# A change to a kernel

A Trainium2 kernel in Tile for eight cores. Each change is traced through the code before it is run; then its result is given, and at the end why.

## The inputs

From the reference program:

~~~python
D_MODEL = 2048
BATCH = 1
SEQ = 256
DEPTH = 1
GRID_W = 64
CTX_LEN = 256
EPS = 1e-6
MLA_HEADS = 8
MLA_NOPE = 128
MLA_ROPE = 64
MLA_V = 128
MLA_Q_RANK = 512
MLA_KV_RANK = 512
MLA_SCALE = (MLA_NOPE + MLA_ROPE) ** -0.5
ROPE_BASE = 10000.0
NA_HEADS = 4
NA_HEAD_DIM = 128
NA_KH = 8
NA_KW = 16
NA_SCALE = NA_HEAD_DIM ** -0.5
FN_GROUPS = 4
FN_CH = 128
MLA_WIDTH = MLA_HEADS * MLA_V
NA_WIDTH = NA_HEADS * NA_HEAD_DIM
FN_WIDTH = FN_GROUPS * FN_CH
MIX_WIDTH = MLA_WIDTH + NA_WIDTH + FN_WIDTH
IN_SPLITS = (MLA_Q_RANK, MLA_KV_RANK, MLA_ROPE, NA_WIDTH, NA_WIDTH, NA_WIDTH, FN_WIDTH)
IN_COLS = sum(IN_SPLITS)
D_FF = 5632
CONV_W = 3
Q_BLOCK = 128
kernel_name = 'hybrid_mla_natten_fnet_convffn_prefix'
_drawn_inputs = setup_float32
def setup_float32(seed: int = 0) -> dict:
    key = jax.random.key(0)
    ks = jax.random.split(key, 24)
    D = D_MODEL
    def nrm(k, shape, scale):
        return jax.random.normal(k, shape, jnp.float32) * scale
    return {
        'x': nrm(ks[0], (BATCH, SEQ, D), 1.0),
        'c': nrm(ks[1], (BATCH, D), 1.0),
        'ctx': nrm(ks[2], (BATCH, CTX_LEN, D), 1.0),
        'c_ctx': nrm(ks[3], (D,), 1.0),
        'w_mod': nrm(ks[4], (DEPTH, D, 6 * D), D ** -0.5),
        'b_mod': nrm(ks[5], (DEPTH, 6 * D), 0.02),
        'g_attn': 1.0 + nrm(ks[6], (DEPTH, D), 0.02),
        'g_ffn': 1.0 + nrm(ks[7], (DEPTH, D), 0.02),
        'w_in': nrm(ks[8], (DEPTH, D, IN_COLS), D ** -0.5),
        'g_q': 1.0 + nrm(ks[9], (DEPTH, MLA_Q_RANK), 0.02),
        'w_uq': nrm(ks[10], (DEPTH, MLA_Q_RANK, MLA_HEADS * (MLA_NOPE + MLA_ROPE)), MLA_Q_RANK ** -0.5),
        'g_kv': 1.0 + nrm(ks[11], (DEPTH, MLA_KV_RANK), 0.02),
        'w_ukv': nrm(ks[12], (DEPTH, MLA_KV_RANK, MLA_HEADS * (MLA_NOPE + MLA_V)), MLA_KV_RANK ** -0.5),
        'na_rpb': nrm(ks[13], (DEPTH, NA_HEADS, 2 * NA_KH - 1, 2 * NA_KW - 1), 0.1),
        'w_fnet': nrm(ks[14], (DEPTH, FN_GROUPS, FN_CH, FN_CH), FN_CH ** -0.5),
        'w_out': nrm(ks[15], (DEPTH, MIX_WIDTH, D), MIX_WIDTH ** -0.5),
        'w_up': nrm(ks[16], (DEPTH, D, 2 * D_FF), D ** -0.5),
        'conv_w': nrm(ks[17], (DEPTH, CONV_W, 2 * D_FF), CONV_W ** -0.5),
        'conv_b': nrm(ks[18], (DEPTH, 2 * D_FF), 0.02),
        'w_down': nrm(ks[19], (DEPTH, D_FF, D), D_FF ** -0.5),
        'g_final': 1.0 + nrm(ks[20], (D,), 0.02),
    }
def setup_float32(seed=0):
    import zlib
    import numpy as np
    out = dict(_drawn_inputs(seed))
    spreads = {}
    factors = {'g_attn': 8.0,
     'g_ffn': 3.832,
     'g_q': 8.0,
     'g_kv': 8.0,
     'na_rpb': 8.0,
     'conv_b': 4.87,
     'g_final': 2.891}
    for name, (base, spread) in spreads.items():
        noise = np.random.default_rng([zlib.crc32(name.encode()), seed]).standard_normal(out[name].shape)
        drawn = base * np.exp(spread * noise) if base else spread * noise
        out[name] = __import__('jax').numpy.asarray(drawn.astype(out[name].dtype))
    for name, factor in factors.items():
        out[name] = (out[name] * factor).astype(out[name].dtype)
    return out
def setup_inputs():
    return {k: jnp.asarray(v).astype(jnp.bfloat16) for k, v in setup_float32(0).items()}
~~~

## The kernel

This version passes the check below.

~~~python
import math
import numpy as np
import ml_dtypes
import concourse.bass as bass
from concourse import mybir
from concourse.libnrt import PhysicalAddress, get_dma_mask_from_physical, logical_to_physical_core_id
BF = mybir.dt.bfloat16
F32 = mybir.dt.float32
HF = mybir.dt.float16
U16 = mybir.dt.uint16
ACT = mybir.ActivationFunctionType
OP = mybir.AluOpType
AX = mybir.AxisListType
EPS = 1e-6
MLA_SCALE = (128 + 64) ** -0.5
NA_SCALE = 128 ** -0.5
CORES = ("core_a", "core_b", "hbm")
GROUPS = [list(range(8))]
NEG = -1e30
def input_shard_spec():
    return {
        "x": (None, None, CORES),
        "ctx": (None, None, CORES),
        "w_out": (None, None, CORES),
        "w_down": (None, None, CORES),
        "w_uq": (None, None, CORES),
        "w_ukv": (None, None, CORES),
    }
def _constants():
    n = np.arange(128)
    ang = 2 * np.pi * np.outer(n, n) / 128
    w = np.arange(64)
    cs = np.clip(w - 8, 0, 48)
    kc = np.arange(64)
    mask = np.where((kc[None] >= cs[:, None]) & (kc[None] < cs[:, None] + 16), 0.0, NEG)
    mask = np.concatenate([mask, mask], 0)
    J = np.zeros((128, 128))
    for j in range(31):
        J[j, 78 - j] = 1.0
    big = np.concatenate([np.eye(128), np.cos(ang), np.sin(ang), mask, J], 1)
    l = np.arange(256)
    a2 = 2 * np.pi * np.outer(l, l) / 256
    s = 1.0 / math.sqrt(256 * 128)
    C = (np.cos(a2) * s).reshape(2, 128, 2, 128)
    S = (-np.sin(a2) * s).reshape(2, 128, 2, 128)
    dft = np.stack([C, S], 0)
    dft = dft.transpose(3, 2, 0, 1, 4).reshape(2, 128, 512)
    f = 10000.0 ** (-np.arange(16) / 16.0)
    pos = np.arange(256)
    ar = (pos // 64)[:, None] * f
    ac = (pos % 64)[:, None] * f
    Ct = np.concatenate([np.cos(ar), np.cos(ar), np.cos(ac), np.cos(ac)], 1)
    St = np.concatenate([-np.sin(ar), np.sin(ar), -np.sin(ac), np.sin(ac)], 1)
    rope = np.stack([Ct, St], 0).reshape(2, 2, 128, 64).transpose(2, 0, 1, 3).reshape(128, 256)
    own = np.zeros((8, 64, 2, 64))
    own[4:, :, 0] = 1.0
    own[:4, :, 0] = Ct.reshape(4, 64, 64)
    own[:4, :, 1] = St.reshape(4, 64, 64)
    b = ml_dtypes.bfloat16
    return big.astype(b), np.ascontiguousarray(dft).astype(b), rope.astype(np.float32), own.reshape(512, 128).astype(np.float32)
def kernel(tc, ins, outs):
    nc = tc.nc
    out = outs[0]
    c_big, c_dft, c_rope, c_own = _constants()
    t_big = nc.inline_tensor(c_big, name="c_big")
    t_dft = nc.inline_tensor(c_dft, name="c_dft")
    t_rope = nc.inline_tensor(c_rope, name="c_rope")
    t_own = nc.inline_tensor(c_own, name="c_own")
    V, A, T, G, SP = nc.vector, nc.scalar, nc.tensor, nc.gpsimd, nc.sync
    sync_dep = mybir.DependencyInfo(mybir.DependencyClass.Sync, mybir.DependencyReason.DATA)
    with tc.sbuf_pool(name="ov", bufs=1) as ov, tc.sbuf_pool(name="wt", bufs=1) as wp, tc.sbuf_pool(name="sb", bufs=1) as sb, \
            tc.psum_pool(name="ps", bufs=8) as pp, \
            tc.manual_schedule(engines={mybir.EngineType.PE, mybir.EngineType.DVE, mybir.EngineType.Activation, mybir.EngineType.SP, mybir.EngineType.Pool}):
        def psum(dt=F32):
            return pp.tile([128, 512 if dt == F32 else 1024], dt, tag="bank", name="bank")
        def st(shape, dt, name):
            return sb.tile(shape, dt, name=name)
        stream = []
        def wdma(out_ap, in_ap, after=None, ahead=1150000):
            d = SP.dma_start(out=out_ap, in_=in_ap)
            if after is not None:
                tc.add_manual_dep(d.ins, after.ins.name, sync_dep, reason="exchange first")
            run = in_ap.shape[-1] * 2
            size = 2 * math.prod(in_ap.shape) * (1 if run >= 512 else 2)
            total = 0
            for prev, n in reversed(stream):
                total += n
                if total >= ahead:
                    tc.add_manual_dep(d.ins, prev.ins.name, sync_dep, reason="stream depth")
                    break
            stream.append((d, size))
            return d
        dummy = st([128, 1], F32, "dummy")
        V.memset(dummy[:], 0.0)
        def preload(func, in_ap):
            A.activation(out=dummy[0:in_ap.shape[0], :], in_=in_ap, func=func, scale=0.0)
        pid = SP.partition_id()
        head = pid // 2
        half = pid % 2
        preload(ACT.Silu, dummy[:])
        xc = ov.tile([128, 4, 256], BF, name="xc", offset=72 * 1024)
        A.dma_start(out=xc[:, 0:2, :], in_=ins["x"][0].rearrange("(t p) c -> p t c", p=128))
        A.dma_start(out=xc[:, 2:4, :], in_=ins["ctx"][0].rearrange("(t p) c -> p t c", p=128))
        cc_raw = st([128, 2, 16], BF, "cc_raw")
        A.dma_start(out=cc_raw[:, 0, :], in_=ins["c"][0].rearrange("(p k) -> p k", p=128))
        A.dma_start(out=cc_raw[:, 1, :], in_=ins["c_ctx"].rearrange("(p k) -> p k", p=128))
        big = st([128, 576], BF, "big")
        G.dma_start(out=big[:], in_=t_big[:, :])
        og = ov.tile([128, 8, 256], HF, name="og", offset=0)
        nfg = ov.tile([128, 2, 8, 128], HF, name="nfg", offset=4 * 1024)
        cg = ov.tile([128, 8, 512], HF, name="cg", offset=8 * 1024)
        cst = st([128, 8, 4], F32, "cst")
        sst = st([128, 8, 4], F32, "sst")
        hT = ov.tile([128, 2, 8, 512], HF, name="hT", offset=16 * 1024 + 256)
        krg = ov.tile([128, 4, 8, 64], HF, name="krg", offset=80 * 1024)
        xg = st([128, 8, 520], U16, "xg")
        kvbA = ov.tile([128, 2, 512], HF, name="kvbA", offset=46 * 1024 + 256)
        kvbB = ov.tile([128, 2, 256], HF, name="kvbB", offset=48 * 1024 + 256)
        def open_block(bufs, n):
            cm = tc.collective(replica_groups=GROUPS, shared_outs=bufs, sems=n)
            return cm, cm.__enter__()
        def bcast(cc, i, dst, src, repeat):
            cc.remote_dma_broadcast_einops(dst, src, remote_sem=cc.sems[i], repeat=repeat)
            cc.wait_inc(cc.sems[i], 16, acquire=[dst])
        blk1, cc1 = open_block([og[:], nfg[:], cg[:], cst[:], sst[:], hT[:], krg[:], xg[:], kvbA[:], kvbB[:]], 12)
        prm = st([112, 128], BF, "prm")
        G.dma_start(out=prm[0:96, :], in_=ins["b_mod"][0].rearrange("(k p) -> k p", p=128))
        G.dma_start(out=prm[96:112, :], in_=ins["g_attn"][0].rearrange("(k p) -> k p", p=128))
        prm3 = st([96, 128], BF, "prm3")
        V.memset(prm3[:], 0.0)
        G.dma_start(out=prm3[0:4, :], in_=ins["g_q"][0].rearrange("(k p) -> k p", p=128))
        G.dma_start(out=prm3[4:8, :], in_=ins["g_kv"][0].rearrange("(k p) -> k p", p=128))
        G.dma_start(out=prm3[8:24, :], in_=ins["g_ffn"][0].rearrange("(k p) -> k p", p=128))
        G.dma_start(out=prm3[32:92, 0:31], in_=ins["na_rpb"][0].rearrange("h a b -> (h a) b"))
        ident, cosc, sinc = big[:, 0:128], big[:, 128:256], big[:, 256:384]
        maskc, J = big[:, 384:448], big[:, 448:576]
        vpid = V.partition_id()
        vhalf = vpid % 2
        tpid = T.partition_id()
        thalf = tpid % 2
        apid = A.partition_id()
        ahalf = apid % 2
        wm = ins["w_mod"][0].rearrange("(p k) (ch c) -> p k ch c", p=128, ch=6)
        wmod = {}
        for ch in (0, 1):
            wmod[ch] = ov.tile([128, 16, 256], BF, name=f"wmod{ch}", offset=(56 + 8 * ch) * 1024)
        for ch in (2, 4, 3, 5):
            wmod[ch] = wp.tile([128, 16, 256], BF, name=f"wmod{ch}", tag="wmodl", bufs=3)
        def ld_mod(ch, after=None):
            for kh in range(2):
                wdma(wmod[ch][:, kh * 8:kh * 8 + 8], wm[:, kh * 8:kh * 8 + 8, ch, bass.ds(pid * 256, 256)], after=after)
        ld_mod(1)
        ld_mod(0)
        wi = ins["w_in"][0].rearrange("(k p) c -> p k c", p=128)
        def w_in_tile(name, off, col, n=128):
            w = ov.tile([128, 16, n], BF, name=name, offset=off)
            def half_load(kh, after=None):
                wdma(w[:, kh * 8:kh * 8 + 8, :], wi[:, kh * 8:kh * 8 + 8, col], after=after)
            return w, half_load
        w_low, ld_low = w_in_tile("w_low", 32 * 1024 + 256, bass.ds(pid * 128, 128))
        w_a, ld_a = w_in_tile("w_a", 36 * 1024 + 256, bass.ds(head * 128 + half * 512 + 1600, 128))
        w_b, ld_b = w_in_tile("w_b", 42 * 1024 + 256, bass.ds(head * 128 + half * 1536 + 1088, 128))
        ld_low(0)
        ld_low(1)
        sqd = ov.tile([128, 4, 256], BF, name="sqd", offset=78 * 1024)
        ssp = st([128, 4], F32, "ssp")
        for tt in (0, 1):
            V.scalar_tensor_tensor(out=sqd[:, tt], in0=xc[:, tt], scalar=1.0, in1=xc[:, tt], op0=OP.mult, op1=OP.mult,
                                   accum_out=ssp[:, tt:tt + 1])
        for tt in (2, 3):
            A.activation(out=sqd[:, tt], in_=xc[:, tt], func=ACT.Square, accum_out=ssp[:, tt:tt + 1])
        cs = st([128, 16, 2], HF, "cs")
        A.activation(out=cs[:].rearrange("p k v -> p v k"), in_=cc_raw[:], func=ACT.Silu)
        preload(ACT.Sqrt, ssp[:, 2:3])
        identh = st([128, 128], HF, "identh")
        V.tensor_copy(identh[:], ident)
        identf = st([128, 128], F32, "identf")
        V.tensor_copy(identf[:], ident)
        onesh = st([128, 128], HF, "onesh")
        V.memset(onesh[:], 1.0)
        onesb = st([1, 128], BF, "onesb")
        V.memset(onesb[:], 1.0)
        onesf = st([128, 128], F32, "onesf")
        V.memset(onesf[:], 1.0)
        epsb = st([128, 1], F32, "epsb")
        V.memset(epsb[:], EPS)
        def rsqrt_mean(dst, ss, n, shape, name):
            sq_ = st(shape, F32, name + "_sq")
            A.activation(out=sq_[:], in_=ss, func=ACT.Sqrt, bias=epsb[0:shape[0], :], scale=1.0 / n)
            V.reciprocal(out=dst, in_=sq_[:])
        bcast(cc1, 0, sst[:], ssp[:], "R p f -> S p R f")
        w_kro = st([128, 2, 64], BF, "w_kro")
        w_uq = wp.tile([128, 4, 192], BF, name="w_uq")
        w_ukv = wp.tile([128, 4, 256], BF, name="w_ukv")
        rope = st([128, 2, 2, 64], F32, "rope")
        def mod_cols(p, chs):
            for ch in chs:
                for t in range(2):
                    i = (ch * 2 + t) * 2
                    for k in range(16):
                        T.matmul(p[:, i:i + 2], lhsT=wmod[ch][:, k, t * 128:t * 128 + 128], rhs=cs[:, k, :],
                                 start=k == 0, stop=k == 15)
        pm1 = psum()
        mod_cols(pm1, (1,))
        pm0 = [psum(), psum()]
        pxt = [psum(HF), psum(HF)]
        def mod0(kh):
            for t in range(2):
                for k in range(kh * 8, kh * 8 + 8):
                    T.matmul(pm0[t][:, 0:2], lhsT=wmod[0][:, k, t * 128:t * 128 + 128], rhs=cs[:, k, :], start=k == 0, stop=k == 15)
        ss0 = st([128, 4], F32, "ss0")
        V.tensor_reduce(out=ss0[:], in_=sst[:].rearrange("p s t -> p t s"), axis=AX.X, op=OP.add)
        rs0 = st([128, 4], F32, "rs0")
        rsqrt_mean(rs0[:], ss0[:], 2048, [128, 4], "rs0")
        pt = psum(BF)
        T.transpose(pt[:, 0:112], prm[:], ident[0:112, 0:112])
        prmT = st([128, 112], F32, "prmT")
        bown = st([128, 6, 2], F32, "bown")
        gao = st([128, 2], F32, "gao")
        mod0(0)
        xn = ov.tile([128, 4, 256], HF, name="xn", offset=74 * 1024)
        for tt in range(4):
            V.tensor_scalar(out=xn[:, tt], in0=xc[:, tt], scalar1=rs0[:, tt:tt + 1], scalar2=None, op0=OP.mult)
        for v in range(2):
            for t in range(2):
                for tt in range(2):
                    T.transpose(pxt[v][:, t * 256 + tt * 128:t * 256 + tt * 128 + 128],
                                xn[:, v * 2 + tt, t * 128:t * 128 + 128], identh[:])
        V.tensor_copy(prmT[:], pt[:, 0:112])
        V.tensor_copy(bown[:], prmT[:, 0:96].rearrange("p (ch k) -> p ch k", ch=6)[:, :, bass.ds(vpid * 2, 2)])
        V.tensor_copy(gao[:], prmT[:, bass.ds(vpid * 2 + 96, 2)])
        m1 = st([128, 2, 2, 2], F32, "m1")
        A1 = st([128, 2, 2], F32, "A1")
        V.tensor_tensor(out=m1[:, 1], in0=pm1[:, 4:8].rearrange("p (t v) -> p t v", t=2),
                        in1=bown[:, 1, :].unsqueeze(2).to_broadcast([128, 2, 2]), op=OP.add)
        V.scalar_tensor_tensor(out=A1[:], in0=m1[:, 1], scalar=1.0, in1=gao[:].unsqueeze(2).to_broadcast([128, 2, 2]),
                               op0=OP.add, op1=OP.mult)
        mod0(1)
        pxr = psum(BF)
        for t in range(2):
            for tt in range(2):
                T.transpose(pxr[:, t * 256 + tt * 128:t * 256 + tt * 128 + 128], xc[:, tt, t * 128:t * 128 + 128], ident)
        xsT = st([128, 2, 256], BF, "xsT")
        for t in range(2):
            V.tensor_scalar(out=m1[:, 0, t], in0=pm0[t][:, 0:2], scalar1=bown[:, 0, t:t + 1], scalar2=None, op0=OP.add)
        hown = ov.tile([128, 2, 512], HF, name="hown", offset=76 * 1024)
        for t in range(2):
            hi = V.tensor_scalar(out=hown[:, t, 0:256], in0=pxt[0][:, t * 256:t * 256 + 256], scalar1=A1[:, t, 0:1],
                                 scalar2=m1[:, 0, t, 0:1], op0=OP.mult, op1=OP.add)
            A.activation(out=hown[:, t, 256:512], in_=pxt[1][:, t * 256:t * 256 + 256], func=ACT.Identity,
                         scale=A1[:, t, 1:2], bias=m1[:, 0, t, 1:2])
            bcast(cc1, 1 + t, hT[:, t], hown[:, t], "R p f -> S p R f")
        A.copy(out=xsT[:].rearrange("p t c -> p (t c)"), in_=pxr[:, 0:512])
        def h_all(k):
            return hT[:, k % 2, k // 2, :]
        def h_x(k):
            return hT[:, k % 2, k // 2, 0:256]
        KS = list(range(0, 16, 2)) + list(range(1, 16, 2))
        def proj(out_, w, rhs):
            for k in KS:
                T.matmul(out_, lhsT=w[:, k, :], rhs=rhs(k), start=k == KS[0], stop=k == KS[-1])
        wdma(w_kro[:], ins["w_in"][0][bass.ds(pid * 256, 256), 1024:1088].rearrange("(t p) c -> p t c", p=128), after=hi)
        wdma(rope[:].rearrange("p a b c -> p (a b c)"), t_rope[:, :])
        wdma(w_ukv[:], ins["w_ukv"][0].rearrange("(k p) c -> p k c", p=128))
        ld_a(0)
        ld_a(1)
        T.transpose(pt[:, 128:224], prm3[:], ident[0:96, 0:96])
        prmT3 = st([128, 96], F32, "prmT3")
        V.tensor_copy(prmT3[:], pt[:, 128:224])
        rpbT = st([31, 5], BF, "rpbT")
        V.tensor_copy(rpbT[:], prmT3[0:31, bass.ds((vpid // 2) * 15 + 38 - vhalf * 2, 5)])
        gown = st([128, 1], F32, "gown")
        V.tensor_copy(gown[:], prmT3[:, bass.ds(vpid, 1)])
        gfo = st([128, 2], F32, "gfo")
        V.tensor_copy(gfo[:], prmT3[:, bass.ds(vpid * 2 + 8, 2)])
        pb = psum()
        pbv = pb[:, 0:320].rearrange("p (k i) -> p k i", i=5)
        def na_bias(lo, hi_):
            for kc in range(lo, hi_):
                T.matmul(pbv[0:64, kc, :], lhsT=J[0:31, 63 - kc:127 - kc], rhs=rpbT[:], start=True, stop=True)
        na_bias(0, 32)
        pw = psum()
        def warm(n):
            for _ in range(n):
                T.matmul(pw[:], lhsT=ident, rhs=big[:, 0:512], start=True, stop=True)
        warm(6)
        pl = [psum(), psum()]
        for k in KS:
            for v in range(2):
                T.matmul(pl[v][:, 0:256], lhsT=w_low[:, k, :], rhs=h_all(k)[:, v * 256:v * 256 + 256], start=k == KS[0], stop=k == KS[-1])
        low = st([128, 512], HF, "low")
        lst = st([128, 4], F32, "lst")
        lowi = V.tensor_scalar(out=low[:, 0:256], in0=pl[0][:, 0:256], scalar1=gown[:], scalar2=None, op0=OP.mult)
        A.mul(out=low[:, 256:512], in_=pl[1][:, 0:256], mul=gown[:])
        lowsq = st([128, 512], HF, "lowsq")
        for v in range(2):
            A.activation(out=lowsq[:, v * 256:v * 256 + 256], in_=pl[v][:, 0:256], func=ACT.Square)
        bcast(cc1, 3, cg[:], low[:], "R p f -> S p R f")
        def rope_nat(dst, pv, tab, t1, t2):
            V.tensor_tensor(out=t1, in0=pv, in1=tab[0], op=OP.mult)
            sv, rv, tv = [z.rearrange("p t (a b c) -> p t a b c", a=2, b=2) for z in (pv, tab[1], t2)]
            for b in range(2):
                V.tensor_tensor(out=tv[:, :, :, b, :], in0=sv[:, :, :, 1 - b, :], in1=rv[:, :, :, b, :], op=OP.mult)
            if dst is not None:
                V.tensor_tensor(out=dst, in0=t1, in1=t2, op=OP.add)
        pkr = psum()
        for tt in range(4):
            for t in range(2):
                T.matmul(pkr[:, tt * 64:tt * 64 + 64], lhsT=hown[:, t, tt * 128:tt * 128 + 128], rhs=w_kro[:, t, :],
                         start=t == 0, stop=t == 1)
        na_bias(32, 64)
        nab = st([128, 4, 64], BF, "nab")
        pst = psum()
        for tt in range(4):
            T.matmul(pst[:, tt:tt + 1], lhsT=lowsq[:, tt * 128:tt * 128 + 128], rhs=onesh[:, 0:1], start=True, stop=True)
        krp = st([128, 4, 64], HF, "krp")
        kt1 = st([128, 2, 2, 64], F32, "kt1")
        pkv = pkr[:, 0:256].rearrange("p (t c) -> p t c", t=4)
        rope_nat(krp[:, 0:2], pkv[:, 0:2], (rope[:, 0], rope[:, 1]), kt1[:, 0], kt1[:, 1])
        V.tensor_copy(krp[:, 2:4], pkv[:, 2:4])
        V.tensor_copy(lst[:], pst[:, 0:4])
        bcast(cc1, 9, cst[:], lst[:], "R p f -> S p R f")
        bcast(cc1, 4, krg[:], krp[:], "R p t f -> S p t R f")
        for rl_ in range(2):
            V.scalar_tensor_tensor(out=nab[rl_ * 64:rl_ * 64 + 64], in0=pbv[0:64, :, 1 - rl_:5 - rl_].rearrange("p k i -> p i k"),
                                   scalar=1.0 / NA_SCALE, in1=maskc[0:64].unsqueeze(1).to_broadcast([64, 4, 64]),
                                   op0=OP.mult, op1=OP.add)
        w_fn = st([128, 128], BF, "w_fn")
        dft = st([128, 2, 2, 128], BF, "dft")
        wdma(w_uq[:], ins["w_uq"][0].rearrange("(k p) c -> p k c", p=128), after=lowi)
        ld_b(0)
        ld_b(1)
        wdma(w_fn[:], ins["w_fnet"][0].rearrange("g c d -> (g c) d")[bass.ds(head * 128, 128), :])
        wdma(dft[:].rearrange("p a b c -> p (a b c)"), t_dft.rearrange("h p f -> (h p) f")[bass.ds(half * 128, 128), :])
        w_out = ov.tile([128, 16, 256], BF, name="w_out", offset=101 * 1024)
        wo = ins["w_out"][0].rearrange("(k p) c -> p k c", p=128)
        for kh in range(2):
            wdma(w_out[:, kh * 8:kh * 8 + 8], wo[:, kh * 8:kh * 8 + 8])
        ld_mod(2)
        ld_mod(4)
        wu = ins["w_up"][0].rearrange("(k p) c -> p k c", p=128)
        w_up = ov.tile([128, 16, 1408], BF, name="w_up", offset=56 * 1024)
        def ld_up(gv, c0, cn, n, after=None):
            for kh in range(n):
                ks = slice(kh * 16 // n, (kh + 1) * 16 // n)
                wdma(w_up[:, ks, gv * 704 + c0:gv * 704 + c0 + cn],
                     wu[:, ks, bass.ds(pid * 704 + gv * 5632 + c0, cn)], after=after)
        def pair_send(i, buf):
            counts = set()
            for arm in tc.SwitchCoreId([mybir.EngineType.Pool]):
                r = arm.logical % 8
                to = logical_to_physical_core_id(arm.logical - r + (r ^ 1), arm.node_id_4, trn_type="TRN2")
                pa = PhysicalAddress.from_phys(to, node_id=arm.node_id_4)
                mask = get_dma_mask_from_physical(int(arm) % 128, to)
                counts.add(bin(mask).count("1"))
                ap = buf[:, r % 2, :]
                cc1.remote_dma(ap, ap, remote_sem=cc1.sems[i], pid=pa.pnc, routing_id=pa.rid, dma_engine_mask=mask)
            (n,) = counts
            cc1.wait_inc(cc1.sems[i], n, acquire=[buf[:]])
        pa = psum()
        def a_mm(lo, hi_):
            for k in KS[lo:hi_]:
                T.matmul(pa[:], lhsT=w_a[:, k, :], rhs=h_all(k), start=k == KS[0], stop=k == KS[-1])
        a_mm(0, 4)
        a_mm(4, 8)
        na_kT, vT, fT = kvbA[:, 0, :], kvbA[:, 1, :], kvbB[:, 1, :]
        ssq = st([128, 6], F32, "ssq")
        V.tensor_reduce(out=ssq[:, 0:2], in_=cst[:, 0:4, 0:2].rearrange("p s t -> p t s"), axis=AX.X, op=OP.add)
        V.tensor_reduce(out=ssq[:, 2:6], in_=cst[:, 4:8, :].rearrange("p s t -> p t s"), axis=AX.X, op=OP.add)
        rqk = st([128, 6], F32, "rqk")
        rsqrt_mean(rqk[:], ssq[:], 512, [128, 6], "rqk")
        sq_sc = st([128, 2], F32, "sq_sc")
        V.tensor_scalar(out=sq_sc[:], in0=rqk[:, 0:2], scalar1=MLA_SCALE, scalar2=None, op0=OP.mult)
        def softmax_m(ps_in, scale_ap, scale_f, name):
            mx = st([128, 1], F32, name + "mx")
            V.tensor_reduce(out=mx[:], in_=ps_in, axis=AX.X, op=OP.max)
            nb = st([128, 1], F32, name + "nb")
            if scale_ap is not None:
                V.tensor_scalar(out=nb[:], in0=mx[:], scalar1=scale_ap, scalar2=-1.0, op0=OP.mult, op1=OP.mult)
            else:
                V.tensor_scalar(out=nb[:], in0=mx[:], scalar1=-scale_f, scalar2=None, op0=OP.mult)
            return nb
        def softmax_e(ps_in, scale_ap, scale_f, name, nb):
            e = sb.tile([128, 512], HF, name="sme", tag="sme", bufs=3)
            l = st([128, 1], F32, name + "l")
            A.activation(out=e[:], in_=ps_in, func=ACT.Exp, scale=scale_ap if scale_ap is not None else scale_f, bias=nb[:], accum_out=l[:])
            return e, l, name
        def softmax_a(*a):
            return softmax_e(*a, softmax_m(*a))
        def softmax_b(e, l, name):
            rl = st([128, 1], F32, name + "rl")
            V.reciprocal(out=rl[:], in_=l[:])
            pn = sb.tile([128, 512], HF, name="smp", tag="smp", bufs=2)
            V.tensor_scalar(out=pn[:], in0=e[:], scalar1=rl[:], scalar2=None, op0=OP.mult)
            return pn
        def p_transpose(pn, dstT, eng):
            ptp = psum(HF)
            for kt in range(4):
                T.transpose(ptp[:, kt * 128:kt * 128 + 128], pn[:, kt * 128:kt * 128 + 128], identh[:])
            src = ptp[:, 0:512].rearrange("p (k c) -> p k c", k=4)
            if eng is A:
                A.copy(out=dstT, in_=src)
            else:
                V.tensor_copy(dstT, src)
        kvn = st([128, 4, 256], HF, "kvn")
        for tp in range(2):
            p = psum()
            pv = p[:].rearrange("p (t c) -> p t c", t=2)
            for ti in range(2):
                tt = tp * 2 + ti
                for k in range(4):
                    T.matmul(pv[:, ti, :], lhsT=cg[:, 4 + k, tt * 128:tt * 128 + 128], rhs=w_ukv[:, k, :],
                             start=k == 0, stop=k == 3)
            for ti in range(2):
                tt = tp * 2 + ti
                A.mul(out=kvn[:, tt, :], in_=pv[:, ti, :], mul=rqk[:, 2 + tt:3 + tt])
        p = psum()
        pv = p[:].rearrange("p (t c) -> p t c", t=2)
        for tt in range(2):
            for k in range(4):
                T.matmul(pv[:, tt, 0:192], lhsT=cg[:, k, tt * 128:tt * 128 + 128], rhs=w_uq[:, k, :],
                         start=k == 0, stop=k == 3)
        ptk = psum(HF)
        for tt in range(4):
            T.transpose(ptk[:, tt * 128:tt * 128 + 128], kvn[:, tt, 0:128], identh[:])
        kT = st([128, 512], HF, "kT")
        A.copy(out=kT[:], in_=ptk[:, 0:512])
        preload(ACT.Exp, rqk[:, 0:1])
        pk2 = psum()
        for tt in range(4):
            for i in range(4):
                T.matmul(pk2[:, tt * 128:tt * 128 + 128], lhsT=krg[:, tt, 2 * i:2 * i + 2, :].rearrange("p r f -> p (r f)"), rhs=identh[:],
                         start=i == 0, stop=i == 3)
        qn = st([128, 2, 256], HF, "qn")
        V.tensor_copy(qn[:, :, 0:128], pv[:, :, 0:128])
        qt1 = st([128, 2, 64], F32, "qt1")
        qt2 = st([128, 2, 64], F32, "qt2")
        rope_nat(None, pv[:, :, 128:192], (rope[:, 0], rope[:, 1]), qt1[:], qt2[:])
        V.tensor_tensor(out=qn[:, :, 128:256].rearrange("p t (d c) -> p t d c", d=2), in0=qt1[:].unsqueeze(2).to_broadcast([128, 2, 2, 64]),
                        in1=qt2[:].unsqueeze(2).to_broadcast([128, 2, 2, 64]), op=OP.add)
        krT = st([128, 512], HF, "krT")
        V.tensor_copy(krT[:], pk2[:])
        a_mm(8, 12)
        ptq = psum(HF)
        for tt in range(2):
            T.transpose(ptq[:, tt * 128:tt * 128 + 128], qn[:, tt, 0:128], identh[:])
        for tt in range(2):
            T.transpose(ptq[:, 256 + tt * 128:256 + tt * 128 + 128], qn[:, tt, 128:256], identh[:])
        qTr = st([128, 512], HF, "qTr")
        V.tensor_copy(qTr[:], ptq[:, 0:512])
        qT, qrT = qTr[:, 0:256], qTr[:, 256:512]
        a_mm(12, 16)
        ka = A.copy(out=kvbA[:, bass.ds(ahalf, 1), :], in_=pa[:].unsqueeze(1))
        pair_send(10, kvbA)
        pms = []
        for tt in range(2):
            p = psum()
            T.matmul(p[:], lhsT=qT[:, tt * 128:tt * 128 + 128], rhs=kT[:], start=True, stop=False)
            T.matmul(p[:], lhsT=qrT[:, tt * 128:tt * 128 + 128], rhs=krT[:], start=False, stop=True)
            pms.append(p)
        pqf = psum()
        for k in KS:
            T.matmul(pqf[:, 0:256], lhsT=w_b[:, k, :], rhs=h_x(k), start=k == KS[0], stop=k == KS[-1])
        mla_s = [softmax_a(pms[tt][:], sq_sc[:, tt:tt + 1], None, f"mla{tt}") for tt in range(2)]
        kb = A.copy(out=kvbB[:, bass.ds(ahalf, 1), :], in_=pqf[:, 0:256].unsqueeze(1))
        pair_send(11, kvbB)
        pT = st([128, 4, 256], HF, "pT")
        po = psum()
        omsg = st([128, 256], HF, "omsg")
        for tt in range(2):
            mp = softmax_b(*mla_s[tt])
            p_transpose(mp, pT[:, :, tt * 128:tt * 128 + 128], V)
            if tt == 0:
                ptv = psum(HF)
                for t4 in range(4):
                    T.transpose(ptv[:, t4 * 128:t4 * 128 + 128], vT[:, t4 * 128:t4 * 128 + 128], identh[:])
            else:
                p = psum()
                T.matmul(p[:, 0:128], lhsT=cosc, rhs=w_fn[:], start=True, stop=True)
                T.matmul(p[:, 128:256], lhsT=sinc, rhs=w_fn[:], start=True, stop=True)
                gfn = st([128, 256], HF, "gfn")
                A.copy(out=gfn[:], in_=p[:, 0:256])
            for kt in range(4):
                T.matmul(po[:, tt * 128:tt * 128 + 128], lhsT=kvn[:, kt, 128:256], rhs=pT[:, kt, tt * 128:tt * 128 + 128],
                         start=kt == 0, stop=kt == 3)
        oi = A.copy(out=omsg[:], in_=po[:, 0:256])
        bcast(cc1, 6, og[:], omsg[:], "R p f -> S p R f")
        ld_mod(3, after=oi)
        pn = psum()
        na_qT = kvbB[:, 0, bass.ds(thalf * 128, 128)]
        T.matmul(pn[:, 0:256], lhsT=ident, rhs=nab[:].rearrange("p a k -> p (a k)"), start=True, stop=False)
        T.matmul(pn[:, 0:256], lhsT=na_qT, rhs=na_kT[:, 0:256], start=False, stop=True)
        T.matmul(pn[:, 256:512], lhsT=na_qT, rhs=na_kT[:, 256:512], start=True, stop=True)
        p = psum()
        for lb in range(2):
            T.matmul(p[:, lb * 256:lb * 256 + 256], lhsT=fT[:, lb * 128:lb * 128 + 128], rhs=gfn[:], start=True, stop=True)
        na_m = softmax_m(pn[:], None, NA_SCALE, "na")
        na_s = softmax_e(pn[:], None, NA_SCALE, "na", na_m)
        na_v = st([128, 4, 128], HF, "na_v")
        V.tensor_copy(na_v[:].rearrange("p a b -> p (a b)"), ptv[:, 0:512])
        Hf = st([128, 2, 2, 128], HF, "Hf")
        A.copy(out=Hf[:].rearrange("p a b c -> p (a b c)"), in_=p[:])
        na_p = softmax_b(*na_s)
        pm2 = psum()
        mod_cols(pm2, (2,))
        npT = st([128, 4, 128], HF, "npT")
        p_transpose(na_p, npT[:], V)
        po2 = psum()
        for i, (lb, c) in enumerate([(0, 0), (1, 0), (0, 1), (1, 1)]):
            T.matmul(po2[:, 128:256], lhsT=Hf[:, lb, c, :], rhs=dft[:, c, lb, :], start=i == 0, stop=i == 3)
        for kt in range(4):
            T.matmul(po2[:, 0:128], lhsT=na_v[:, kt, :], rhs=npT[:, kt, :], start=kt == 0, stop=kt == 3)
        nfmsg = st([128, 2, 128], HF, "nfmsg")
        ni = V.tensor_copy(nfmsg[:].rearrange("p a b -> p (a b)"), po2[:, 0:256])
        bcast(cc1, 5, nfg[:], nfmsg[:], "R p a f -> S p a R f")
        prm2 = st([88, 64], BF, "prm2")
        for r0, src in ((0, ins["conv_w"][0]), (66, ins["conv_b"])):
            n = src.shape[0]
            for g in range(2):
                for v in range(n):
                    SP.dma_start(out=prm2[r0 + v * 22 + g * 11:r0 + v * 22 + g * 11 + 11, :],
                                 in_=src[v, bass.ds(pid * 704 + g * 5632, 704)].rearrange("(k p) -> k p", p=64))
        ld_up(0, 0, 256, 2)
        pm2v = pm2[:, 8:20].rearrange("p (a b) -> p a b", b=2)[:, :, 0]
        m2 = st([128, 6], F32, "m2")
        A2 = st([128, 2], F32, "A2")
        x1T = st([128, 2, 256], F32, "x1T")
        x1sq = st([128, 2, 256], HF, "x1sq")
        xmsg = st([128, 520], U16, "xmsg")
        xmb = xmsg[:, 0:516].bitcast(BF)
        px = [psum(), psum()]
        for kq in range(2):
            if kq == 1:
                mod_cols(pm2, (4, 3))
            for t in range(2):
                for kt in range(kq * 8, kq * 8 + 8):
                    if kt < 8:
                        rhs = og[:, kt, :]
                    else:
                        a, h = (kt - 8) // 4, (kt - 8) % 4
                        rhs = nfg[:, a, 2 * h:2 * h + 2, :]
                    T.matmul(px[t][:, 0:256], lhsT=w_out[:, kt, t * 128:t * 128 + 128], rhs=rhs, start=kt == 0, stop=kt == 15)
        V.tensor_tensor(out=m2[:, 0:2], in0=pm2v[:, 0:2], in1=bown[:, 2, :], op=OP.add)
        V.tensor_tensor(out=m2[:, 2:4], in0=pm2v[:, 2:4], in1=bown[:, 3, :], op=OP.add)
        V.tensor_tensor(out=m2[:, 4:6], in0=pm2v[:, 4:6], in1=bown[:, 4, :], op=OP.add)
        V.scalar_tensor_tensor(out=A2[:], in0=m2[:, 4:6], scalar=1.0, in1=gfo[:], op0=OP.add, op1=OP.mult)
        for t in range(2):
            V.tensor_copy(xmb[:, t * 258 + 256:t * 258 + 258], m2[:, 2 + t:3 + t].to_broadcast([128, 2]))
        ps1 = psum()
        for t in range(2):
            V.scalar_tensor_tensor(out=x1T[:, t, :], in0=px[t][:, 0:256], scalar=m2[:, t:t + 1], in1=xsT[:, t, :],
                                   op0=OP.mult, op1=OP.add)
            A.activation(out=x1sq[:, t, :], in_=x1T[:, t, :], func=ACT.Square)
            xi = V.tensor_scalar(out=xmb[:, t * 258:t * 258 + 256], in0=x1T[:, t, :], scalar1=A2[:, t:t + 1], scalar2=None, op0=OP.mult)
            if t == 0:
                bcast(cc1, 7, xg[:, :, 0:258], xmsg[:, 0:258], "R p f -> S p R f")
        for tt in range(2):
            for t in range(2):
                T.matmul(ps1[:, tt:tt + 1], lhsT=x1sq[:, t, tt * 128:tt * 128 + 128], rhs=onesh[:, 0:1], start=t == 0, stop=t == 1)
        V.tensor_copy(xmsg[:, 516:520].bitcast(F32), ps1[:, 0:2])
        bcast(cc1, 8, xg[:, :, 258:520], xmsg[:, 258:520], "R p f -> S p R f")
        xgv = xg[:, :, 0:516].bitcast(BF).rearrange("p r (t c) -> p r t c", t=2)
        xgst = xg[:, :, 516:520].bitcast(F32)
        ld_up(1, 0, 256, 2, after=xi)
        for gv in range(2):
            ld_up(gv, 256, 448, 4)
        wd = ins["w_down"][0].rearrange("(s q) c -> s q c", q=704)
        w_dn = ov.tile([128, 5, 8, 256], BF, name="w_dn", offset=24 * 1024)
        w_dh = ov.tile([64, 8, 256], BF, name="w_dh", offset=44 * 1024)
        ld_mod(5)
        for j in range(5):
            wdma(w_dn[:, j], wd[:, j * 128:j * 128 + 128, :].rearrange("s p c -> p s c"))
        wdma(w_dh[:], wd[:, 640:704, :].rearrange("s p c -> p s c"))
        gfr = st([1, 256], BF, "gfr")
        SP.dma_start(out=gfr[:], in_=ins["g_final"].rearrange("(a c) -> a c", a=1)[:, bass.ds(pid * 256, 256)])
        ss1 = st([128, 2], F32, "ss1")
        V.tensor_reduce(out=ss1[:], in_=xgst.rearrange("p s t -> p t s"), axis=AX.X, op=OP.add)
        rs1 = st([128, 2], F32, "rs1")
        rsqrt_mean(rs1[:], ss1[:], 2048, [128, 2], "rs1")
        preload(ACT.Silu, rs1[:, 0:1])
        dg = st([128, 2, 128], F32, "dg")
        for tt in range(2):
            V.tensor_scalar(out=dg[:, tt, :], in0=identf[:], scalar1=rs1[:, tt:tt + 1], scalar2=None, op0=OP.mult)
        blk1.__exit__(None, None, None)
        w_mix = ov.tile([128, 16, 128], BF, name="w_mix", offset=48 * 1024)
        actg = ov.tile([128, 5, 8, 256], BF, name="actg", offset=0 * 1024)
        acth = ov.tile([64, 8, 256], BF, name="acth", offset=20 * 1024)
        ygt = [ov.tile([128, 8, 256], BF, name=f"yg{tt}", offset=101 * 1024 + tt * 4096) for tt in range(2)]
        ysg = st([128, 2, 8, 1], F32, "ysg")
        blk2, cc2 = open_block([actg[:], acth[:], ygt[0][:], ygt[1][:], ysg[:]], 10)
        rsb = st([128, 256], F32, "rsb")
        def up_mm(j):
            p = psum()
            for i in range(16):
                k = 2 * (i % 8) + i // 8
                if j < 5:
                    w = w_up[:, k, j * 128:j * 128 + 128]
                elif j < 10:
                    w = w_up[:, k, 704 + (j - 5) * 128:704 + (j - 4) * 128]
                else:
                    w = w_mix[:, k, :]
                T.matmul(p[:, 0:257], lhsT=w, rhs=xgv[:, k // 2, k % 2, 0:257], start=i == 0, stop=i == 15)
            return p
        def up_a(j, p):
            P = sb.tile([128, 258], F32, name="P", tag="P", bufs=3)
            V.tensor_tensor(out=P[:, 1:257], in0=p[:, 0:256], in1=rsb[:], op=OP.mult)
            V.tensor_scalar(out=P[:, 0:258:257], in0=p[:, 256:257].to_broadcast([128, 2]), scalar1=-1.0, scalar2=None, op0=OP.mult)
            bb = sb.tile([128, 1], F32, name="bb", tag="bb", bufs=3)
            V.scalar_tensor_tensor(out=bb[:], in0=p[:, 256:257], scalar=cws[:, j:j + 1], in1=cvp[:, 3, j:j + 1], op0=OP.mult, op1=OP.add)
            u = sb.tile([128, 256], F32, name="u", tag="u", bufs=6)
            A.activation(out=u[:], in_=P[:, 1:257], func=ACT.Identity, scale=cvp[:, 1, j:j + 1], bias=bb[:])
            return P, u
        def up_b(j, P, u):
            V.scalar_tensor_tensor(out=u[:], in0=P[:, 0:256], scalar=cvp[:, 0, j:j + 1], in1=u[:], op0=OP.mult, op1=OP.add)
            V.scalar_tensor_tensor(out=u[:], in0=P[:, 2:258], scalar=cvp[:, 2, j:j + 1], in1=u[:], op0=OP.mult, op1=OP.add)
            us[j] = u
            if j < 5 or j == 10:
                sg = ov.tile([128, 256], F32, name=f"sg{j}", offset=(52 + {4: 0, 10: 1}.get(j, j)) * 1024)
                n = 128 if j < 5 else 64
                A.activation(out=sg[0:n], in_=u[0:n], func=ACT.Silu)
                sgs[j] = sg
            if j == 10:
                gate(5, sgs[10], u[64:128, :], 64)
            elif j >= 5:
                gate(j - 5, sgs[j - 5], u[:], 128)
        def gate(j, sg, vv, n):
            am = sb.tile([128, 256], BF, name="am", tag="am", bufs=3)
            ai = V.tensor_tensor(out=am[0:n], in0=sg[0:n], in1=vv, op=OP.mult)
            dst = actg[:, j] if j < 5 else acth[:]
            bcast(cc2, j, dst, am[0:n], "R p f -> S p R f")
            return ai
        x1n = st([128, 2, 256], F32, "x1n")
        order = [0, 1, 5, 6, 2, 3, 4, 7, 8, 9, 10]
        pend, mid, us, sgs = [], [], {}, {}
        def stage_a():
            jj, p = pend.pop(0)
            mid.append((jj, *up_a(jj, p)))
        warm(5)
        for n, j in enumerate(order):
            pend.append((j, up_mm(j)))
            if n == 0:
                prb = psum()
                T.matmul(prb[:, 0:256], lhsT=onesf[:], rhs=dg[:].rearrange("p a b -> p (a b)"), start=True, stop=True)
                V.tensor_copy(rsb[:], prb[:, 0:256])
                p = psum(BF)
                for h in range(2):
                    T.transpose(p[h * 64:h * 64 + 64, 0:88], prm2[:], ident[0:88, 0:88])
                cvp = st([128, 4, 11], F32, "cvp")
                for h in range(2):
                    pv = p[h * 64:h * 64 + 64, 0:88].rearrange("p (v g k) -> p v g k", v=4, g=2)
                    cv = cvp[h * 64:h * 64 + 64]
                    V.tensor_copy(cv[:, :, 0:10].rearrange("p v (g j) -> p v g j", g=2), pv[:, :, :, h:h + 9:2])
                    V.tensor_copy(cv[:, :, 10], pv[:, :, h, 10])
                cws = st([128, 11], F32, "cws")
                V.tensor_tensor(out=cws[:], in0=cvp[:, 0], in1=cvp[:, 1], op=OP.add)
                V.tensor_tensor(out=cws[:], in0=cws[:], in1=cvp[:, 2], op=OP.add)
            else:
                stage_a()
            if n >= 2:
                up_b(*mid.pop(0))
            if n == 3:
                p = psum()
                for tt in range(2):
                    for t in range(2):
                        T.transpose(p[:, tt * 256 + t * 128:tt * 256 + t * 128 + 128], x1T[:, t, tt * 128:tt * 128 + 128], identf[:])
                A.copy(out=x1n[:].rearrange("p a b -> p (a b)"), in_=p[:])
            if n == 8:
                V.tensor_copy(w_mix[:, :, 0:64], w_up[:, :, 640:704])
                V.tensor_copy(w_mix[:, :, 64:128], w_up[:, :, 1344:1408])
        stage_a()
        up_b(*mid.pop(0))
        up_b(*mid.pop(0))
        preload(ACT.Sqrt, us[10][:, 0:1])
        def down_mms(pd, tt, j):
            for s in range(8):
                if j < 5:
                    l, r = actg[:, j, s, tt * 128:tt * 128 + 128], w_dn[:, j, s, :]
                else:
                    l, r = acth[:, s, tt * 128:tt * 128 + 128], w_dh[:, s, :]
                T.matmul(pd[:, 0:256], lhsT=l, rhs=r, start=(j == 0 and s == 0), stop=(j == 5 and s == 7))
        yo = ov.tile([128, 2, 2048], BF, name="yo", offset=64 * 1024)
        x1g = st([128, 2, 256], F32, "x1g")
        def finish(pd, tt):
            x2 = ov.tile([128, 256], F32, name=f"x2{tt}", offset=72 * 1024 + tt * 1024)
            yf = ov.tile([128, 256], F32, name=f"yf{tt}", offset=78 * 1024 + tt * 1024)
            ymsg = ov.tile([128, 256], BF, name=f"ymsg{tt}", offset=74 * 1024 + tt * 1024)
            x2q = ov.tile([128, 256], BF, name=f"x2q{tt}", offset=81 * 1024 + tt * 512)
            x2s = st([128, 1], F32, f"x2s{tt}")
            V.tensor_tensor(out=yf[:], in0=pd[:, 0:256], in1=gg[:], op=OP.mult)
            V.tensor_tensor(out=ymsg[:], in0=yf[:], in1=x1g[:, tt], op=OP.add)
            bcast(cc2, 6 + tt, ygt[tt][:], ymsg[:], "R p f -> S p R f")
            V.tensor_tensor(out=x2[:], in0=pd[:, 0:256], in1=gt2b[:], op=OP.mult)
            V.tensor_tensor(out=x2[:], in0=x2[:], in1=x1n[:, tt], op=OP.add)
            A.activation(out=x2q[:], in_=x2[:], func=ACT.Square, accum_out=x2s[:])
            bcast(cc2, 8 + tt, ysg[:, tt], x2s[:], "R p f -> S p R f")
        def store(tt):
            ss2 = st([128, 1], F32, f"ss2{tt}")
            V.tensor_reduce(out=ss2[:], in_=ysg[:, tt].rearrange("p s t -> p t s"), axis=AX.X, op=OP.add)
            rs2 = st([128, 1], F32, f"rs2{tt}")
            rsqrt_mean(rs2[:], ss2[:], 2048, [128, 1], f"rs2{tt}")
            yov = yo[:, tt].rearrange("p (r c) -> p r c", r=8)
            for h, (lo, mid, hi_) in enumerate(((0, 3, 5), (5, 7, 8))):
                V.tensor_scalar(out=yov[:, lo:mid], in0=ygt[tt][:, lo:mid], scalar1=rs2[:], scalar2=None, op0=OP.mult)
                A.mul(out=yov[:, mid:hi_], in_=ygt[tt][:, mid:hi_], mul=rs2[:])
                SP.dma_start(out=out[0, tt * 128:tt * 128 + 128, lo * 256:hi_ * 256], in_=yo[:, tt, lo * 256:hi_ * 256])
        gt2b = st([128, 256], F32, "gt2b")
        gfb = st([128, 256], F32, "gfb")
        pm3 = psum()
        mod_cols(pm3, (5,))
        gt2 = st([128, 2], F32, "gt2")
        V.tensor_tensor(out=gt2[:], in0=pm3[:, 20:24].rearrange("p (a b) -> p a b", b=2)[:, :, 0], in1=bown[:, 5, :], op=OP.add)
        dg2 = st([128, 2, 128], F32, "dg2")
        for t in range(2):
            V.tensor_scalar(out=dg2[:, t, :], in0=identf[:], scalar1=gt2[:, t:t + 1], scalar2=None, op0=OP.mult)
        pd = [psum(), psum()]
        for j in range(2):
            for tt in range(2):
                down_mms(pd[tt], tt, j)
        pg = psum()
        T.matmul(pg[:, 0:256], lhsT=onesf[:], rhs=dg2[:].rearrange("p a b -> p (a b)"), start=True, stop=True)
        V.tensor_copy(gt2b[:], pg[:, 0:256])
        p = psum()
        T.matmul(p[:, 0:256], lhsT=onesb[0:1, :], rhs=gfr[:], start=True, stop=True)
        A.copy(out=gfb[:], in_=p[:, 0:256])
        gg = st([128, 256], F32, "gg")
        V.tensor_tensor(out=gg[:], in0=gt2b[:], in1=gfb[:], op=OP.mult)
        for tt in range(2):
            V.tensor_tensor(out=x1g[:, tt], in0=x1n[:, tt], in1=gfb[:], op=OP.mult)
        for j in range(2, 4):
            for tt in range(2):
                down_mms(pd[tt], tt, j)
        for tt in range(2):
            for j in range(4, 6):
                down_mms(pd[tt], tt, j)
        for tt in range(2):
            finish(pd[tt], tt)
        for tt in range(2):
            store(tt)
        blk2.__exit__(None, None, None)
~~~

## The check

Each version is built for the chip and then run in the instruction-level simulator with its race detector on. The run must end, and the outputs must be finite and agree with the reference within bounds. A version can fail by a data race, a semaphore race, a deadlock, NaN or inf, wrong values, a read of memory that it has not written, or a refusal by the build. The simulator fills memory that was never written with NaN and refuses most reads of bytes that still belong to an earlier tile. Tile gives a tile its slot at its first write; tiles of one tag take their slots in the order in which the code first writes them, while other ready work may be reordered; a deadlock over slots is found when the kernel is built.

## Change 1, to the kernel above

~~~diff
--- before.py
+++ after.py
@@ -112,7 +112,7 @@
         cst = st([128, 8, 4], F32, "cst")
         sst = st([128, 8, 4], F32, "sst")
         hT = ov.tile([128, 2, 8, 512], HF, name="hT", offset=16 * 1024 + 256)
-        krg = ov.tile([128, 4, 8, 64], HF, name="krg", offset=80 * 1024)
+        krg = ov.tile([128, 8, 4, 64], HF, name="krg", offset=80 * 1024)
         xg = st([128, 8, 520], U16, "xg")
         kvbA = ov.tile([128, 2, 512], HF, name="kvbA", offset=46 * 1024 + 256)
         kvbB = ov.tile([128, 2, 256], HF, name="kvbB", offset=48 * 1024 + 256)
@@ -182,6 +182,8 @@
         V.memset(onesb[:], 1.0)
         onesf = st([128, 128], F32, "onesf")
         V.memset(onesf[:], 1.0)
+        krT = st([128, 512], HF, "krT")
+        V.memset(krT[:], 0.0)
         epsb = st([128, 1], F32, "epsb")
         V.memset(epsb[:], EPS)
         def rsqrt_mean(dst, ss, n, shape, name):
@@ -290,7 +292,7 @@
                 T.matmul(pl[v][:, 0:256], lhsT=w_low[:, k, :], rhs=h_all(k)[:, v * 256:v * 256 + 256], start=k == KS[0], stop=k == KS[-1])
         low = st([128, 512], HF, "low")
         lst = st([128, 4], F32, "lst")
-        lowi = V.tensor_scalar(out=low[:, 0:256], in0=pl[0][:, 0:256], scalar1=gown[:], scalar2=None, op0=OP.mult)
+        V.tensor_scalar(out=low[:, 0:256], in0=pl[0][:, 0:256], scalar1=gown[:], scalar2=None, op0=OP.mult)
         A.mul(out=low[:, 256:512], in_=pl[1][:, 0:256], mul=gown[:])
         lowsq = st([128, 512], HF, "lowsq")
         for v in range(2):
@@ -318,9 +320,19 @@
         pkv = pkr[:, 0:256].rearrange("p (t c) -> p t c", t=4)
         rope_nat(krp[:, 0:2], pkv[:, 0:2], (rope[:, 0], rope[:, 1]), kt1[:, 0], kt1[:, 1])
         V.tensor_copy(krp[:, 2:4], pkv[:, 2:4])
-        V.tensor_copy(lst[:], pst[:, 0:4])
+        lowi = V.tensor_copy(lst[:], pst[:, 0:4])
         bcast(cc1, 9, cst[:], lst[:], "R p f -> S p R f")
-        bcast(cc1, 4, krg[:], krp[:], "R p t f -> S p t R f")
+        bcast(cc1, 4, krg[:], krp[:], "R p t f -> S p R t f")
+        gpid = G.partition_id()
+        prm2 = st([88, 64], BF, "prm2")
+        for r0, src in ((0, ins["conv_w"][0]), (66, ins["conv_b"])):
+            n = src.shape[0]
+            for g in range(2):
+                for v in range(n):
+                    G.dma_start(out=prm2[r0 + v * 22 + g * 11:r0 + v * 22 + g * 11 + 11, :],
+                                 in_=src[v, bass.ds(gpid * 704 + g * 5632, 704)].rearrange("(k p) -> k p", p=64))
+        gfr = st([1, 256], BF, "gfr")
+        G.dma_start(out=gfr[:], in_=ins["g_final"].rearrange("(a c) -> a c", a=1)[:, bass.ds(gpid * 256, 256)])
         for rl_ in range(2):
             V.scalar_tensor_tensor(out=nab[rl_ * 64:rl_ * 64 + 64], in0=pbv[0:64, :, 1 - rl_:5 - rl_].rearrange("p k i -> p i k"),
                                    scalar=1.0 / NA_SCALE, in1=maskc[0:64].unsqueeze(1).to_broadcast([64, 4, 64]),
@@ -340,8 +352,8 @@
         ld_mod(4)
         wu = ins["w_up"][0].rearrange("(k p) c -> p k c", p=128)
         w_up = ov.tile([128, 16, 1408], BF, name="w_up", offset=56 * 1024)
-        def ld_up(gv, c0, cn, n, after=None):
-            for kh in range(n):
+        def ld_up(gv, c0, cn, n, after=None, part=None):
+            for kh in part or range(n):
                 ks = slice(kh * 16 // n, (kh + 1) * 16 // n)
                 wdma(w_up[:, ks, gv * 704 + c0:gv * 704 + c0 + cn],
                      wu[:, ks, bass.ds(pid * 704 + gv * 5632 + c0, cn)], after=after)
@@ -427,10 +439,10 @@
         A.copy(out=kT[:], in_=ptk[:, 0:512])
         preload(ACT.Exp, rqk[:, 0:1])
         pk2 = psum()
-        for tt in range(4):
-            for i in range(4):
-                T.matmul(pk2[:, tt * 128:tt * 128 + 128], lhsT=krg[:, tt, 2 * i:2 * i + 2, :].rearrange("p r f -> p (r f)"), rhs=identh[:],
-                         start=i == 0, stop=i == 3)
+        for h in range(2):
+            for r in range(8):
+                T.matmul(pk2[:, h * 128:h * 128 + 128], lhsT=krg[:, r, 2 * h:2 * h + 2, :].rearrange("p t f -> p (t f)"), rhs=identh[:],
+                         start=r == 0, stop=r == 7)
         qn = st([128, 2, 256], HF, "qn")
         V.tensor_copy(qn[:, :, 0:128], pv[:, :, 0:128])
         qt1 = st([128, 2, 64], F32, "qt1")
@@ -438,8 +450,10 @@
         rope_nat(None, pv[:, :, 128:192], (rope[:, 0], rope[:, 1]), qt1[:], qt2[:])
         V.tensor_tensor(out=qn[:, :, 128:256].rearrange("p t (d c) -> p t d c", d=2), in0=qt1[:].unsqueeze(2).to_broadcast([128, 2, 2, 64]),
                         in1=qt2[:].unsqueeze(2).to_broadcast([128, 2, 2, 64]), op=OP.add)
-        krT = st([128, 512], HF, "krT")
-        V.tensor_copy(krT[:], pk2[:])
+        for q in range(2):
+            pr = slice(q * 64, q * 64 + 64)
+            V.tensor_copy(krT[pr].rearrange("p (h q c) -> p h q c", h=2, q=2)[:, :, q, :],
+                          pk2[pr, 0:256].rearrange("p (h c) -> p h c", h=2))
         a_mm(8, 12)
         ptq = psum(HF)
         for tt in range(2):
@@ -513,14 +527,8 @@
         nfmsg = st([128, 2, 128], HF, "nfmsg")
         ni = V.tensor_copy(nfmsg[:].rearrange("p a b -> p (a b)"), po2[:, 0:256])
         bcast(cc1, 5, nfg[:], nfmsg[:], "R p a f -> S p a R f")
-        prm2 = st([88, 64], BF, "prm2")
-        for r0, src in ((0, ins["conv_w"][0]), (66, ins["conv_b"])):
-            n = src.shape[0]
-            for g in range(2):
-                for v in range(n):
-                    SP.dma_start(out=prm2[r0 + v * 22 + g * 11:r0 + v * 22 + g * 11 + 11, :],
-                                 in_=src[v, bass.ds(pid * 704 + g * 5632, 704)].rearrange("(k p) -> k p", p=64))
         ld_up(0, 0, 256, 2)
+        ld_up(1, 0, 256, 2, part=(0,))
         pm2v = pm2[:, 8:20].rearrange("p (a b) -> p a b", b=2)[:, :, 0]
         m2 = st([128, 6], F32, "m2")
         A2 = st([128, 2], F32, "A2")
@@ -561,7 +569,7 @@
         bcast(cc1, 8, xg[:, :, 258:520], xmsg[:, 258:520], "R p f -> S p R f")
         xgv = xg[:, :, 0:516].bitcast(BF).rearrange("p r (t c) -> p r t c", t=2)
         xgst = xg[:, :, 516:520].bitcast(F32)
-        ld_up(1, 0, 256, 2, after=xi)
+        ld_up(1, 0, 256, 2, after=xi, part=(1,))
         for gv in range(2):
             ld_up(gv, 256, 448, 4)
         wd = ins["w_down"][0].rearrange("(s q) c -> s q c", q=704)
@@ -571,8 +579,6 @@
         for j in range(5):
             wdma(w_dn[:, j], wd[:, j * 128:j * 128 + 128, :].rearrange("s p c -> p s c"))
         wdma(w_dh[:], wd[:, 640:704, :].rearrange("s p c -> p s c"))
-        gfr = st([1, 256], BF, "gfr")
-        SP.dma_start(out=gfr[:], in_=ins["g_final"].rearrange("(a c) -> a c", a=1)[:, bass.ds(pid * 256, 256)])
         ss1 = st([128, 2], F32, "ss1")
         V.tensor_reduce(out=ss1[:], in_=xgst.rearrange("p s t -> p t s"), axis=AX.X, op=OP.add)
         rs1 = st([128, 2], F32, "rs1")
~~~

### Trace

1. The hunks, in order.
 - `krg` becomes `[128, 8, 4, 64]` at the same offset, 80 KiB.
 - `krT` (pool `sb`) is allocated early and zeroed by `V.memset(krT[:], 0.0)`.
 - `lowi` no longer names the scaling of `low[:, 0:256]`. It names the copy into `lst`.
 - Broadcast 4 uses the pattern `"R p t f -> S p R t f"`.
 - `gpid = G.partition_id()` is new. The eight loads of `prm2` and the one of `gfr` move from SP to the Pool queue, and earlier.
 - `ld_up` gains `part`.
 - The `pk2` loop runs over `h` in 2 and `r` in 8 and fills columns 0:256.
 - Two half-partition copies replace the full copy into `krT`.
 - `ld_up(1, 0, 256, 2)` is split: `part=(0,)` early without `after`, `part=(1,)` in the old place with `after=xi`.
 - The old SP loads of `prm2` and `gfr` go away.

2. Shape and place of `krg`. Old bytes per partition are 4·8·64·2 = 4096, and new are 8·4·64·2 = 4096, covering 80 to 84 KiB. `sqd` ends at 78 + 2 = 80 KiB, so there is no overlap. The source `krp` is `[128, 4, 64]`, i.e. p, t, f. The destination axes p, R, t, f are 128, 8, 4, 64, which match `krg`. Sender rank r therefore lands in `krg[:, r]`. The wait stays `cc.wait_inc(cc.sems[i], 16, acquire=[dst])` on sem 4 with the whole `krg` as `dst`. No index or count differs.

3. Does `pk2` still sum the eight partial keys? For h=0, r=0, the weights are `krg[:, 0, 0:2, :]` as [128 tokens, 128 (t f)], contiguous in the free dimension. With `rhs=identh[:]` the result is [(t f), token]: rows 0–63 hold token tile 0 and rows 64–127 tile 1. r runs 0..7 with start at 0 and stop at 7, so all ranks are added. For h=1 the slice is 2:4: tiles 2 and 3 in columns 128:256. The start at h=1, r=0 clears the written bits of the whole 2 KiB bank but not its data. The Trainium skill's PSUM page says only the bits are cleared, and the h=0 group has already stopped. Columns 0:128 stay intact. Nothing is lost here.

4. The copies into `krT`. The view `"p (h q c) -> p h q c"` of 512 columns has c = 128. For q=0, rows 0:64, destinations are column blocks (h,0), i.e. tiles 0 and 2, from `pk2[0:64, 0:256]` as [64, 2, 128]. For q=1, rows 64:128, they are tiles 1 and 3. That agrees with tile = 2h + q from step 3. Both operands of each copy start on the same partition, 0 or 64, and shapes are [64, 2, 128] on each side. A single PSUM input with an fp16 SBUF output is legal on the Vector engine. Columns 256:512 of `pk2` are unwritten; does anything read them? Both reads stop at 256.

5. Who fills the other halves of `krT`? Rows 64:128 of tiles 0 and 2, and rows 0:64 of tiles 1 and 3, come only from the memset, which covers the full [128, 512]. The memset and the copies are on the Vector engine with overlapping bytes of one tile, which Tile orders. No other write to `krT` exists, and the old allocation was removed, so the name stands once.

6. Does the score keep its value? `qn[:, :, 128:256]` holds the rotated query twice (`d=2`), so `qrT` rows 0–63 equal rows 64–127. Formerly each half was multiplied by half the ranks' sum. Now, for tile 1, rows 0–63 give zero and rows 64–127 give the dot product with the full sum. For tile 2 the roles swap. Each of the 64 components counts once. The value is the same apart from rounding to fp16 once instead of twice.

7. Can the later `lowi` deadlock? `w_uq` on SP now waits for `V.tensor_copy(lst[:], pst[:, 0:4])`. That needs `pst`, which needs `lowsq`, and on TensorE it follows `pkr` and `na_bias(32, 64)`. On Vector it follows `rope_nat` and the copies into `krp`. These need `w_kro` and `rope`, both issued on SP before `w_uq`, with `after=hi` well earlier. Nothing before `lst` reads `w_uq`, `w_b`, `w_fn` or `dft`, which sit behind it on SP. No cycle forms, and `lowi` is assigned before its only use.

8. The Pool loads. `gpid` is obtained on Pool, and the offsets `gpid * 704 + g * 5632` are used by Pool DMAs, so register and issuer match. Rows for `conv_w`: v=0,g=0 gives 0:11; v=1,g=0 gives 22:33; v=2,g=1 gives 55:66. For `conv_b`, n=1: 66:77 and 77:88. All 88 rows are written, with 704 = 11·64 elements per load. `gfr` gets 256. Dtypes are equal, so no cast occurs; the skill's DMA page allows plain DMAs from the Pool queue anyway. The readers are the transposes of `prm2[:]` at n == 0 and the `gfb` matmul, both later and on the same tiles. Tile adds their waits.

9. Can these loads hold up Pool? They wait for no compute result, only for their own untouched slots and for earlier Pool work. Every core runs all nine, outside the `SwitchCoreId` arms. So the broadcasts behind them are delayed, not blocked.

10. The early half of `w_up`. `part=(0,)` writes k 0:8, columns 704:960, i.e. 56 KiB up to at most 78 KiB, over `wmod0`, `wmod1`, `xc`, `xn` and `hown`. Is dropping `after=xi` a hazard? `ld_up(0, 0, 256, 2)` just before it on SP opens the tile `w_up`, and that first write must wait for the release of every tile under 56–100 KiB, `krg` and the source `hown` included. SP issues the new load after that wait. The readers of those tiles (`pk2`, `pkr`, broadcasts 1 and 2) all precede. `part=(1,)` supplies k 8:16, so with both every row is loaded once; `part or range(n)` gives (0,) and (1,), since neither tuple is empty.

11. Space: `krT`, `prm2` and `gfr` move without changing size, and `krg` is equal. No pool grows.

12. Forecast: no fault is found. The riskiest new access is the matmul over `krT` halves that the copies skip, closed by `V.memset(krT[:], 0.0)`. Next is the unguarded `w_up` half, closed by the preceding `ld_up(0, 0, 256, 2)`. Remaining doubt lies in the builder's handling of register offsets in Pool DMAs within the collective block. A pass is expected.

Verdict before the run: it passes the check (chance of passing: 88 in 100).

### Result

The version passed the check.

## Why change 1 passed

A near version failed with a data race:

~~~text
concourse.bass_interp.WorkerRaceCondition: Worker process crashed during simulation: 1 (exit code 1), 2 (exit code 1), 3 (exit code 1), 4 (exit code 1), 5 (exit code 1), 6 (exit code 1), 7 (exit code 1), 8 (exit code 1)
[cut]
~~~

From that version to this one:

~~~diff
--- before.py
+++ after.py
@@ -183,4 +183,6 @@
         onesf = st([128, 128], F32, "onesf")
         V.memset(onesf[:], 1.0)
+        krT = st([128, 512], HF, "krT")
+        V.memset(krT[:], 0.0)
         epsb = st([128, 1], F32, "epsb")
         V.memset(epsb[:], EPS)
@@ -449,6 +451,8 @@
         V.tensor_tensor(out=qn[:, :, 128:256].rearrange("p t (d c) -> p t d c", d=2), in0=qt1[:].unsqueeze(2).to_broadcast([128, 2, 2, 64]),
                         in1=qt2[:].unsqueeze(2).to_broadcast([128, 2, 2, 64]), op=OP.add)
-        krT = st([128, 2, 128], HF, "krT")
-        V.tensor_copy(krT[:].rearrange("p h c -> p (h c)"), pk2[:, 0:256])
+        for q in range(2):
+            pr = slice(q * 64, q * 64 + 64)
+            V.tensor_copy(krT[pr].rearrange("p (h q c) -> p h q c", h=2, q=2)[:, :, q, :],
+                          pk2[pr, 0:256].rearrange("p (h c) -> p h c", h=2))
         a_mm(8, 12)
         ptq = psum(HF)
@@ -467,7 +471,5 @@
             p = psum()
             T.matmul(p[:], lhsT=qT[:, tt * 128:tt * 128 + 128], rhs=kT[:], start=True, stop=False)
-            for kt in range(4):
-                ps_ = slice(kt % 2 * 64, kt % 2 * 64 + 64)
-                T.matmul(p[:, kt * 128:kt * 128 + 128], lhsT=qrT[ps_, tt * 128:tt * 128 + 128], rhs=krT[ps_, kt // 2, :], start=False, stop=kt == 3)
+            T.matmul(p[:], lhsT=qrT[:, tt * 128:tt * 128 + 128], rhs=krT[:], start=False, stop=True)
             pms.append(p)
         pqf = psum()
~~~

The change folds `krT` so that key tiles 0 and 2 sit on partitions 0–63, and tiles 1 and 3 on 64–127. It could most easily break in the score product. The passing version still contracts all 128 partitions in one instruction, `T.matmul(p[:], lhsT=qrT[:, tt * 128:tt * 128 + 128], rhs=krT[:], start=False, stop=True)`. `V.memset(krT[:], 0.0)` makes the unfilled halves add zero, and the two half copies place the rest.

The near version skipped the zeros. It ran four matmuls with `ps_ = slice(kt % 2 * 64, kt % 2 * 64 + 64)`: kt 0 and 2 on rows 0–63, kt 1 and 3 on rows 64–127, all into the one bank of `p`. The deciding rule, from the Trainium skill's PSUM page, is that different row tiles may not access one PSUM bank at once and that software must order them, whichever columns they write. Tile adds only queue order between two TensorE writes to one tile, which does not cover row tiles. The message reports a race and a crash of every worker but names no pair. Of the lines that differ, only the kt matmuls make accesses that Tile leaves to queue order; the pair is likely two neighbours among them. On trn2 the page measures error 1004, or silently wrong sums at 1–2 columns; this kernel was not run there.

The trace in hindsight. The forecast was right. Steps 5 and 6 decided it: the memset covers the unfilled halves, and the full-depth product then counts each of the 64 components once. Step 12 rightly named the zeroed `krT` halves as the riskiest access. The trace asked only whether those halves hold defined values and add nothing to the score, though. It never asked what the full-depth matmul avoids: two row tiles writing one bank. The pass settles step 12's doubt about the builder's handling of register offsets in the Pool loads, and, in the simulator only, step 10's unguarded `w_up` half.

To carry over. When a change folds a matmul operand onto partition halves, check whether the products then run as partial-row matmuls from different row tiles into one PSUM bank; zero padding with one full-depth matmul avoids that.
